# A change to a kernel

A Trainium2 kernel in raw Bass. Each change is traced through the code before it is run; then its result is given, and at the end why.

## The inputs

From the reference program:

~~~python
D_MODEL = 1024
BATCH = 1
SEQ = 256
DEPTH = 2
DEC_BATCH = 8
DEC_SEQ = 1
PAST_LEN = 2048
PAGE_SIZE = 128
POOL_WIDTH = D_MODEL // 2
POOL_WINDOWS = (2, 4, 8, 16)
POOL_GROUPS = len(POOL_WINDOWS)
POOL_GROUP_DIM = POOL_WIDTH // POOL_GROUPS
POOL_BUF = max(POOL_WINDOWS) - 1
RET_HEADS = 8
RET_HEAD_DIM = 64
RET_WIDTH = RET_HEADS * RET_HEAD_DIM
RET_CHUNK = 128
ROPE_THETA = 10000.0
MIX_WIDTH = POOL_WIDTH + RET_WIDTH
IN_WIDTH = POOL_WIDTH + 4 * RET_WIDTH
D_FF = 2816
N_EXPERTS = 8
TOP_K = 2
D_FF_EXPERT = 1408
N_DENSE = (DEPTH + 1) // 2
N_MOE = DEPTH // 2
PLE_DIM = 256
NORM_EPS = 1e-6
kernel_name = "hymba_pool_retention_moe_step"
_drawn_inputs = setup_inputs
def setup_inputs(seed: int = 0) -> dict:
    key = jax.random.key(seed)
    ks = jax.random.split(key, 24)
    f32 = jnp.float32
    nrm = lambda k, s, sc: jax.random.normal(k, s, f32) * sc
    return {
        "x_prompt": nrm(ks[0], (BATCH, SEQ, D_MODEL), 1.0),
        "x_sample": nrm(ks[1], (DEC_BATCH, DEC_SEQ, D_MODEL), 1.0),
        "state_pool": nrm(ks[2], (DEPTH, DEC_BATCH, POOL_BUF, POOL_WIDTH), 1.0),
        "state_ret": nrm(ks[3], (DEPTH, DEC_BATCH, RET_HEADS, RET_HEAD_DIM, RET_HEAD_DIM), 0.5),
        "p_prompt": nrm(ks[4], (DEPTH, BATCH, SEQ, PLE_DIM), 1.0),
        "p_sample": nrm(ks[5], (DEPTH, DEC_BATCH, DEC_SEQ, PLE_DIM), 1.0),
        "norm1": 1.0 + nrm(ks[6], (DEPTH, D_MODEL), 0.05),
        "w_in": nrm(ks[7], (DEPTH, D_MODEL, IN_WIDTH), D_MODEL ** -0.5),
        "w_pool": nrm(ks[8], (DEPTH, POOL_GROUPS, POOL_GROUP_DIM, POOL_GROUP_DIM), POOL_GROUP_DIM ** -0.5),
        "pool_scale": 1.0 + nrm(ks[9], (DEPTH, POOL_WIDTH), 0.1),
        "w_o": nrm(ks[10], (DEPTH, MIX_WIDTH, D_MODEL), MIX_WIDTH ** -0.5),
        "norm2": 1.0 + nrm(ks[11], (DEPTH, D_MODEL), 0.05),
        "ffn_w_gate": nrm(ks[12], (N_DENSE, D_MODEL, D_FF), D_MODEL ** -0.5),
        "ffn_w_up": nrm(ks[13], (N_DENSE, D_MODEL, D_FF), D_MODEL ** -0.5),
        "ffn_w_down": nrm(ks[14], (N_DENSE, D_FF, D_MODEL), D_FF ** -0.5),
        "moe_router": nrm(ks[15], (N_MOE, D_MODEL, N_EXPERTS), D_MODEL ** -0.5),
        "moe_w_gate": nrm(ks[16], (N_MOE, N_EXPERTS, D_MODEL, D_FF_EXPERT), D_MODEL ** -0.5),
        "moe_w_up": nrm(ks[17], (N_MOE, N_EXPERTS, D_MODEL, D_FF_EXPERT), D_MODEL ** -0.5),
        "moe_w_down": nrm(ks[18], (N_MOE, N_EXPERTS, D_FF_EXPERT, D_MODEL), D_FF_EXPERT ** -0.5),
        "w_ple": nrm(ks[19], (DEPTH, PLE_DIM, D_MODEL), PLE_DIM ** -0.5),
        "w_ple_gate": nrm(ks[20], (DEPTH, D_MODEL, D_MODEL), D_MODEL ** -0.5),
        "final_norm": 1.0 + nrm(ks[21], (D_MODEL,), 0.05),
    }
def setup_inputs(seed=0):
    import zlib
    import numpy as np
    out = dict(_drawn_inputs(seed))
    spreads = {}
    factors = {}
    for name, (base, spread) in spreads.items():
        noise = np.random.default_rng([zlib.crc32(name.encode()), seed]).standard_normal(out[name].shape)
        drawn = base * np.exp(spread * noise) if base else spread * noise
        out[name] = __import__('jax').numpy.asarray(drawn.astype(out[name].dtype))
    for name, factor in factors.items():
        out[name] = (out[name] * factor).astype(out[name].dtype)
    return out
~~~

## The kernel

This version passes the check below. Parts that the changes do not touch are left out, as marked.

~~~python
from contextlib import ExitStack
import numpy as np
import concourse.bass as bass
from concourse import mybir
F32 = mybir.dt.float32
F32R = mybir.dt.float32r
I32 = mybir.dt.int32
ALU = mybir.AluOpType
ACT = mybir.ActivationFunctionType
AX_X = mybir.AxisListType.X
P = 128
D = 1024
DC = D // P
NP = 256
NS = 8
T = NP + NS
# ... lines 17 to 29 left out
CAP = 96
# ... lines 31 to 39 left out
CONST = {}
_at = 0
for _name, _n in (("mean", P), ("eps", 1), ("ident", P), ("hmean", P), ("upper", P), ("gap", 7),
# ... lines 43 to 49 left out
def constants():
# ... lines 51 to 57 left out
    put("mean", np.full((P, P), 1.0 / D, f))
# ... lines 59 to 224 left out
SQUARES_AT = {1: 0, 3: 8, 4: 16, 6: 24}
GAIN = {0: 0, 1: 2, 3: 1}
# ... lines 227 to 270 left out
def program(nc, t):
    with ExitStack() as ctx:
        at = [16512]
        def place(name, shape, dt=F32, offset=None):
            n = 4 * int(np.prod(shape[1:]))
            if offset is None:
                offset = at[0]
                at[0] += (n + 31) // 32 * 32
            return nc.alloc_sbuf_tensor_at(name, list(shape), dt, offset=offset)
        def sem(name):
            return ctx.enter_context(nc.semaphore(name))
# ... lines 282 to 292 left out
        gains = place("gains", [P, 5, DC])
        pscale = place("pscale", [P, DEPTH, PC])
        ssum = place("ssum", [P, T])
        sq = place("sq", [P, 2, T])
        rstd = place("rstd", [P, T])
# ... lines 298 to 318 left out
        warm = place("warm", [1, 1])
# ... lines 320 to 350 left out
        selr = moe("selr", [P, 3, NE], F32R)
        upperr = moe("upperr", [P, P], F32R)
        onesr = moe("onesr", [P, 1], F32R)
        trow = moe("trow", [P, T])
        m1, m2, kx, dm, w1, w2 = (moe(n, [P, 3]) for n in ("m1", "m2", "kx", "dm", "w1", "w2"))
        rs = moe("rs", [P, 3])
        vals = moe("vals", [P, 3, VALS])
        rgv = moe("rgv", [P, 3, 2, VALS], F32R)
        rgs = moe("rgs", [P, 2, 2, VALS])
        lgs = moe("lgs", [NE, T])
        over1 = moe("over1", [P, 1])
        flag = moe("flag", [1, 1], I32)
        empty = moe("empty", [P, 2])
        spare = moe("spare", [P, 1])
        from_row, to_row = moe("from_row", [P, 2, 2], I32), moe("to_row", [P, 2, 2], I32)
        pickT = moe("pickT", [P, T], F32R)
        hid = moe("hid", [P, FE])
        xeh = moe("xeh", [P, DC, 2, CAP], F32R)
        assert cur[0] <= mix_at, (cur[0], mix_at)
        xel = moe("xel", [P, DC, 2, CAP], F32R)
        pick = moe("pick", [P, 3, 2, CAP], F32R)
        hh = moe("hh", [P, 14, CAP], F32R)
        hl = moe("hl", [P, 14, CAP], F32R)
        assert cur[0] <= mix_at + 8 * DC * T, (cur[0], mix_at)
        dead = 16512 + 4 * CONST["cos"][0]
        assert CONST["zeta"][0] - CONST["cos"][0] >= 2 * D
        yh = place("yh", [P, D], F32R, dead)
        yl = place("yl", [P, D], F32R, dead + 4 * D)
        ys = [place(f"ys{a}", [P, D], F32, dead + 4 * a * D) for a in range(2)]
        owt = place("owt", [P, 2, EC * P], F32, arena)
        ohid = place("ohid", [P, EC, T], F32, arena + 8 * EC * P)
        assert 8 * EC * P + 4 * EC * T <= 8 * 3 * D
        osg = place("osg", [P, T], F32, dead)
# ... lines 384 to 389 stand in the diff
        hi_ready, lo_ready, unit_used = sem("hi_ready"), sem("lo_ready"), sem("unit_used")
        x_in, gains_in, top_in = [sem(f"x_in{i}") for i in range(4)], sem("gains_in"), sem("top_in")
        first_in, const_in, layer_in = sem("first_in"), sem("const_in"), sem("layer_in")
        first_hi, first_lo, first_sq, first_sums = sem("first_hi"), sem("first_lo"), sem("first_sq"), sem("first_sums")
        still = sem("still")
        pool_kept, state_out, y_out = sem("pool_kept"), sem("state_out"), sem("y_out")
        acc_full, acc_free = sem("acc_full"), sem("acc_free")
        side_full, side_free = sem("side_full"), sem("side_free")
        part_hi, part_lo, sq_ready, ss_added = sem("part_hi"), sem("part_lo"), sem("sq_ready"), sem("ss_added")
        std_ready = sem("std_ready")
        zeroed, cosed, roped, silu_g = sem("zeroed"), sem("cosed"), sem("roped"), sem("silu_g")
        s_decayed, s_ready, qm_ready = sem("s_decayed"), sem("s_ready"), sem("qm_ready")
        qkp_ready, vsm_ready = sem("qkp_ready"), sem("vsm_ready")
        qxi_ready, wsummed, d_ready = sem("qxi_ready"), sem("wsummed"), sem("d_ready")
        osq_ready, og_ready, stdv_ready = sem("osq_ready"), sem("og_ready"), sem("stdv_ready")
        mix_hi, mix_lo = sem("mix_hi"), sem("mix_lo")
        silu_f, scaled_f, f_hi, f_lo = sem("silu_f"), sem("scaled_f"), sem("f_hi"), sem("f_lo")
        ple_hi, ple_lo, ge_ready, gated = sem("ple_hi"), sem("ple_lo"), sem("ge_ready"), sem("gated")
        upper_ready, moe_zeroed, hg_ready = sem("upper_ready"), sem("moe_zeroed"), sem("hg_ready")
        dm_ready, sig_ready, routed, rowstd = sem("dm_ready"), sem("sig_ready"), sem("routed"), sem("rowstd")
        xt_hi, y_ready, trow_in = sem("xt_hi"), sem("y_ready"), sem("trow_in")
        pick_ready, rgv_ready, rg_full, rg_ready = sem("pick_ready"), sem("rgv_ready"), sem("rg_full"), sem("rg_ready")
        ga_full, xe_hi, xe_lo = sem("ga_full"), sem("xe_hi"), sem("xe_lo")
        sgate_ready, hid_ready = sem("sgate_ready"), sem("hid_ready")
# ... lines 414 to 419 stand in the diff
        xt_out, xg_in, rows_ready = sem("xt_out"), [sem("xg_in0"), sem("xg_in1")], sem("rows_ready")
        sum_clear, sum_added, sum_in = sem("sum_clear"), sem("sum_added"), sem("sum_in")
        swapped, v_out, vb_in = [sem("swapped0"), sem("swapped1")], sem("v_out"), [sem("vb_in0"), sem("vb_in1")]
        kv_ready, sbd_ready = sem("kv_ready"), sem("sbd_ready")
        o_mh, o_ml = sem("o_mh"), sem("o_ml")
        dve_step, pool_step = sem("dve_step"), sem("pool_step")
        def C(name, rows=P):
            a, n = CONST[name]
            return const[0:rows, a:a + n]
        ident, mean = C("ident"), C("mean")
        decay = C("decay").rearrange("p (a c n) -> p a c n", a=2, c=RC)
        xi = C("xi").rearrange("p (c n) -> p c n", c=RC)
        wsel = C("wsel", NS * BUF).rearrange("p (g b) -> p g b", g=PC)
        def side_bank(l, name):
            if name == "over":
                return 7
            return 4 + (SIDE[l, name] - (SIDE[1, "tr0"] if l == 1 and name in LAST[1] else 0)) % 4
        def chunk_full(eng, n):
            by_unit, count = CHUNK_FULL[n]
            eng.wait_ge(unit_used if by_unit else acc_full, count)
        def h_final(eng, stage, m):
            if stage == 0:
                eng.wait_ge(gains_in, 16)
                eng.wait_ge(x_in[m // 2], 16)
            else:
                if stage == 5:
                    eng.wait_ge(h_added, DC * (NE - BY_DMA) + m + 1)
                    return
                if stage in (3, 6):
                    eng.wait_ge(gated, DC * (stage == 6) + m + 1)
                    return
                first = {1: A_WO[0], 2: A_PLE[0] - DC, 4: A_WO[1]}[stage]
                eng.wait_ge(acc_free, first + m + 1)
        def unit_raw(u):
# ... lines 454 to 476 left out
        def _(sp):
# ... lines 478 to 549 left out
            for j in range(4):
                sp.wait_ge(y_ready, 2 * j + 2)
# ... lines 552 to 554 left out
        def _(pe):
# ... lines 556 to 641 left out
                                       row_ready if m == 0 else None)
                            mm.then_inc(acc_full if m < w - 1 else unit_used, 1)
            def ple_chunks(l, chunks):
                u = U_EMB[l]
                pe.wait_ge(lo_ready, u + 1)
                pe.wait_ge(ple_lo, l + 1)
                for m in chunks:
                    chunk(A_PLE[l] + m, A_PLE[l] + m, u, 2, D, m, ph, pl).then_inc(acc_full if m < DC - 1 else unit_used, 1)
            def logits(chunks):
                i = SIDE[1, "lg"]
                pe.wait_ge(side_free, i - 3)
                for c in chunks:
                    pe.wait_ge(hg_ready, c + 1)
                    mm = pe.matmul(bank[side_bank(1, "lg")][0:NE, 0:T], wr[:, c, :], hg[:, c, :], start=(c == 0), stop=(c == DC - 1))
                return mm
            def state_products(l, b):
                pe.wait_ge(s_decayed, RC * (l + 1))
                pe.wait_ge(qm_ready, 2 * (l + 1))
                for s in range(NS):
                    for c in range(RC):
                        a = 2 * (s * RC + c)
                        mm = pe.matmul(b[0:HD, a:a + 2], S[:, s, c, :], qm[:, s, c, :], start=True, stop=True)
                return mm
            def side_step(l, name):
                i = SIDE[l, name]
                if i >= 4:
                    pe.wait_ge(side_free, i - 3)
                b = bank[side_bank(l, name)]
                if name in ("norm1", "norm2"):
                    pe.wait_ge(first_in, 16)
                    if l + i == 0:
                        for c in range(4):
                            pe.wait_ge(first_sums, c + 1)
                            mm = pe.matmul(b[:, 0:T], mean, first[:, 2 * c, :], start=(c == 0), stop=(c == 3))
# ... lines 676 to 684 stand in the diff
                elif name[:2] in ("kt", "vt"):
                    blk = int(name[2])
                    if name[0] == "k":
                        pe.wait_ge(roped, 2 * (l + 1))
                    else:
                        pe.wait_ge(acc_free, A_MIX[l] + 12)
                    for c in range(RC):
                        src = qk[:, 1, c, :] if name[0] == "k" else v[:, c, :]
                        mm = pe.transpose(b[:, c * P:(c + 1) * P], src[:, blk * CH:(blk + 1) * CH], ident)
                elif name == "vs":
                    pe.wait_ge(const_in, 64)
                    pe.wait_ge(acc_free, A_MIX[l] + 12)
                    for c in range(RC):
                        mm = pe.transpose(b[0:NS, c * P:(c + 1) * P], v[:, c, NP:T], ident)
                elif name[:2] == "sc":
                    pe.wait_ge(side_free, i + 1 - 3)
                    blk = int(name[2]) * CH
                    pe.wait_ge(roped, 2 * (l + 1))
                    for c in range(RC):
                        for hp in range(2):
                            rows = slice(hp * HD, (hp + 1) * HD)
                            mm = pe.matmul(bank[side_bank(l, f"{name[:3]}{hp}")][:, c * CH:(c + 1) * CH],
                                           qk[rows, 1, c, blk:blk + CH], qk[rows, 0, c, blk:blk + CH], start=True, stop=True)
                            if c == RC - 1 and hp == 0:
                                mm.then_inc(side_full, 1)
                elif name == "win":
                    pe.wait_ge(layer_in, 64 * (l + 1))
                    for g in range(PC):
                        mm = pe.matmul(b[:, g * NS:(g + 1) * NS], buf[:, g * P:(g + 1) * P], wsel[:, g, :],
                                       start=True, stop=True)
                elif name == "S":
                    pe.wait_ge(side_free, SIDE[l, "kt1"] + 1)
                    for blk in range(2):
                        for c in range(RC):
# ... lines 719 to 775 left out
                elif name == "rt":
                    pe.wait_ge(ss_added, SQUARES_AT[4] + DC)
                    for j, w in BLK:
                        mm = pe.matmul(b[0:w, j:j + 1], ssum[:, j * P:j * P + w], mean[:, 0:1], start=True, stop=True)
                elif name[:2] == "tr":
# ... lines 781 to 783 left out
                    for c in range(4):
                        mm = pe.transpose(b[0:w, c * P:(c + 1) * P], hg[:, 4 * half + c, j * P:j * P + w], ident)
                elif name == "pos":
# ... lines 787 to 789 left out
                    ones = onesr[:, :].to_broadcast([P, P])
# ... lines 791 to 961 left out
            def over_expert(e):
                pe.wait_ge(o_done, e * OVER_DVE + 1)
                for j, w in BLK:
                    mm = pe.matmul(bank[2][:, j * P:j * P + w], ocol[0:w, j:j + 1].to_broadcast([w, P]),
                                   ident[0:w, 0:w], start=True, stop=True)
                mm.then_inc(o_used, 1)
                with pe.Fori(0, EC) as i:
# ... lines 969 to 971 left out
                    for a in range(2):
                        for k in range(DC):
                            mm = pe.matmul(bank[a][:, 0:T], owt[:, a, k * P:(k + 1) * P], hg[:, k, :],
# ... lines 975 to 983 left out
            for l in range(DEPTH):
# ... lines 985 to 1029 left out
                else:
                    overflow = experts()
                    with pe.If(overflow > 0):
                        pe.wait_ge(h_added, DC * (NE - BY_DMA + 1))
                        pe.matmul(bank[3][:, 0:T], mean, ssum[:, :], start=True, stop=True).then_inc(o_mean, 1)
                        pe.wait_ge(o_norm, 1 + DC)
                        with pe.Fori(0, NE) as e:
                            over_expert(e)
                        pe.wait_ge(o_ml, DC)
                if l == 0:
                    ple_chunks(0, range(DC))
                for j in range(4):
                    if l and j == 0:
                        two_chunks(U_PLE[1] + 1, A_PLE[1] + 8, mh, ml, PARTS_AT[5])
                    else:
                        unit_pair(U_PLE[l] + 1 + j, A_PLE[l] + 8 + 2 * j, mh, ml, (part_lo, PARTS_AT[2]) if j == 0 else None)
            side_step(DEPTH, "norm1")
        @block.scalar
        def _(act):
            def hi(u):
                i = LANDING[u]
                act.wait_ge(raw_landed[i % LANDINGS], 16 * (i // LANDINGS + 1))
                if HIGH_LAST[u] >= 0:
                    act.wait_ge(unit_used, HIGH_LAST[u] + 1)
                act.activation(unit_hi(u), unit_raw(u), ACT.Copy).then_inc(hi_ready, 1)
            def ahead(u):
                if u + AHEAD < N_UNITS:
                    hi(u + AHEAD)
            def part(stage, m):
                dst = xh if stage in GAIN else mh
                scale = gains[:, GAIN[stage], m:m + 1] if stage in GAIN else 1.0
                act.activation(dst[:, m, :], h[:, m, :], ACT.Copy, scale=scale).then_inc(part_hi, 1)
            def square(stage, m):
                n = SQUARES_AT[stage] + m
# ... lines 1064 to 1069 stand in the diff
                    part(stage, m)
                square(stage, m)
            def finish_pair(stage, first):
                for m in (first, first + 1):
                    h_final(act, stage, m)
                    if stage in PARTS_AT:
                        part(stage, m)
                for m in (first, first + 1):
                    square(stage, m)
            def token_hi(i):
                j, half = divmod(i, 2)
                w = BLK[j][1]
                act.wait_ge(side_full, FULL[1, f"tr{i}"])
                if j == 2:
                    act.wait_ge(moe_zeroed, 2)
                act.activation(xth[0:w, j, half * 512:(half + 1) * 512], bank[side_bank(1, f"tr{i}")][0:w, :],
                               ACT.Copy).then_inc(xt_hi, 1)
            def gate(l, m):
                n = A_PLE[l] + 8 + m
                chunk_full(act, n)
                if DC * l + m >= 2:
                    act.wait_ge(ge_ready, DC * l + m - 1)
                act.activation(sgp[:, m % 2, :], bank[n % 4][:, 0:T], ACT.Sigmoid).then_inc(acc_free, 1)
            def emb_out(m):
                chunk_full(act, A_PLE[1] + m)
                act.activation(esb[1][:, m, :], bank[(A_PLE[1] + m) % 4][:, 0:T], ACT.Copy).then_inc(acc_free, 1)
            def norm(l, name):
                act.wait_ge(first_in, 16)
                act.wait_ge(side_full, FULL[l, name])
                i = SIDE[l, name] % 4
                act.activation(rstd[:, :], bank[4 + i][:, 0:T], ACT.Sqrt, bias=C("eps")).then_inc(std_ready, 1)
            def silu_g_part(l, c):
                act.wait_ge(acc_free, A_MIX[l] + 16 + c + 1)
                act.activation(sg[:, c, :], sg[:, c, :], ACT.Silu).then_inc(silu_g, 1)
            def feed_forward():
                for half in range(2):
                    n = Count(half)
                    for i, (kind, c, w, a, _) in enumerate(PART):
# ... lines 1108 to 1110 left out
                        for m in range(w):
# ... lines 1112 to 1114 left out
                            elif kind == "up":
                                act.wait_ge(acc_free, n.chunk + (a + m + 1))
                                act.activation(fh[:, c + m, :], hv[:, m, :], ACT.Copy).then_inc(f_hi, 1)
# ... lines 1118 to 1120 left out
            def gathered(p, i, b):
                act.wait_ge(ga_full, STEPS_IN * p + i + 1)
                if p == 0:
                    act.activation(xeh[:, 2 * i:2 * i + 2, :, :].rearrange("p c a s -> p (c a s)"), b[:, 0:4 * CAP],
                                   ACT.Copy).then_inc(xe_hi, 1)
                else:
                    act.activation(xeh[:, i % 2 * 4:i % 2 * 4 + 4, i // 2, :],
                                   b[:, 0:4 * CAP].rearrange("p (c s) -> p c s", c=4), ACT.Copy).then_inc(xe_hi, 1)
            def hid_hi(e, s, b):
# ... lines 1130 to 1132 left out
                act.activation(hh[:, at:at + n, :].rearrange("p c s -> p (c s)"), b[:, 0:n * CAP],
                               ACT.Copy).then_inc(hh_ready, 1)
            def silu_gate(e):
                act.wait_ge(rg_ready, e // 2 + 1)
                act.wait_ge(unit_used, U_FF[1] + MOE_AT["gu", e] + GU_UNITS - 2)
                for s, (lo, n) in enumerate(STEPS):
                    act.activation(hid[0:CAP, lo:lo + n], bank[s][0:CAP, 0:n], ACT.Silu,
                                   scale=rgs[0:CAP, e // 2 % 2, e % 2, 0:1]).then_inc(sgate_ready, 1)
            def y_out_hi(e):
# ... lines 1142 to 1145 left out
                for half in range(2):
                    act.activation(dst[0:CAP, half * 512:(half + 1) * 512], bank[y_bank(e) + half][0:CAP, :], ACT.Copy,
                                   scale=rgs[0:CAP, e // 2 % 2, e % 2, 1 + e:2 + e]).then_inc(y_hi, 1)
            def experts():
                for i in range(2):
                    gathered(0, i, bank[6 + i])
                for kind, e in PHASES:
                    for i in range(GU_UNITS if kind == "gu" else DOWN):
                        split_next(U_FF[1] + MOE_AT[kind, e] + i)
                        if kind == "gu":
                            if e == 0 and i in FIRST_GATHER_AFTER:
                                g = FIRST_GATHER_AFTER[i]
                                gathered(0, g, bank[6 + g % 2])
                                if g == STEPS_IN - 1:
                                    act.wait_ge(dm_ready, 1)
                                    act.activation(w1[:, :], dm[:, :], ACT.Sigmoid)
                                    act.activation(w2[:, :], dm[:, :], ACT.Sigmoid, scale=-1.0).then_inc(sig_ready, 1)
# ... lines 1163 to 1176 left out
                for m in range(DC):
                    h_final(act, 5, m)
                    part(5, m)
            def hi_half(u, half):
                act.wait_ge(raw_landed[LANDING[u]] if u or half else top_in, 16)
                act.activation(unit_half(whi, u, half, HIGH_AT), unit_half(raw, u, half),
                               ACT.Copy).then_inc(hi_ready if half else first_hi, 1)
            act.dma_start(gains[:, :, :], t["gains"]).then_inc(gains_in, 16)
# ... lines 1185 to 1187 left out
            act.activation(rstd[0:1, 0:1], sq[0:1, 0, 0:1], ACT.Sqrt)
            hi_half(0, 0)
            for m in range(DC):
                h_final(act, 0, m)
# ... lines 1192 to 1198 left out
            for l in range(DEPTH):
                for j in range(10):
# ... lines 1201 to 1203 left out
                    if j == 7:
                        act.wait_ge(layer_in, 64 * (l + 1))
                        for c in range(RC):
                            act.activation(S[:, :, c, :], S[:, :, c, :], ACT.Copy,
                                           scale=C("gamma")[:, c:c + 1]).then_inc(s_decayed, 1)
# ... lines 1209 to 1211 left out
                for half in range(2):
                    act.wait_ge(vb_in[half], 32 * (l + 1))
                    act.wait_ge(roped, 2 * (l + 1))
                    for b in range(NS // 2):
                        for c in range(RC):
                            at = NP + NS // 2 * half + b
                            ins = act.activation(vb[half][:, b, c, :], vb[half][:, b, c, :], ACT.Copy, scale=qk[:, 1, c, at:at + 1])
# ... lines 1219 to 1223 left out
                for g in range(PC):
                    act.wait_ge(side_full, FULL[l, f"wp{g}"])
                    act.activation(mh[:, g, :], bank[side_bank(l, f"wp{g}")][:, 0:T], ACT.Copy,
                                   scale=pscale[:, l, g:g + 1]).then_inc(mix_hi, 1)
                silu_g_part(l, 3)
                act.activation(warm[:, :], C("eps", 1), ACT.Sqrt)
                act.wait_ge(side_full, FULL[l, "va"])
                act.activation(rvar[:, :], bank[side_bank(l, "va")][:, 0:T], ACT.Sqrt, bias=C("eps")).then_inc(stdv_ready, 1)
                for c in range(RC):
                    act.wait_ge(side_free, SIDE[l, f"rb{c}"] + 1)
                    act.activation(mh[:, PC + c, :], og[:, c, :], ACT.Copy).then_inc(mix_hi, 1)
                act.wait_ge(s_ready, 2 * (l + 1))
                act.activation(ph[:, :, :].rearrange("p a n -> p (a n)"), pin[:, :, :].rearrange("p a n -> p (a n)"),
                               ACT.Copy).then_inc(ple_hi, 1)
                for j in range(4):
# ... lines 1239 to 1242 left out
                    if l and j == 2:
                        act.wait_ge(state_out, 128)
                        act.activation(upperr[:, :], C("upper"), ACT.Copy).then_inc(upper_ready, 1)
# ... lines 1246 to 1249 left out
                if l:
                    for m in range(2):
                        emb_out(m)
                    token_hi(5)
                    act.wait_ge(side_full, FULL[1, "rt"])
                    act.wait_ge(moe_zeroed, 5)
                    b = bank[side_bank(1, "rt")]
                    act.activation(rs[:, 0:2], b[:, 0:2], ACT.Sqrt, bias=C("eps")).then_inc(rowstd, 1)
                    act.activation(rs[0:NS, 2:3], b[0:NS, 2:3], ACT.Sqrt, bias=C("eps", NS)).then_inc(rowstd, 1)
                    for m in range(2, 6):
                        emb_out(m)
                    for i in (1, 3):
                        token_hi(i)
                    for m in range(6, DC):
                        emb_out(m)
                    experts()
                    act.wait_ge(side_free, SIDE_MOE)
                    with act.If(act.value_load(flag[0:1, 0:1], min_val=0, max_val=2 * T) > 0):
                        act.wait_ge(o_mean, 1)
                        act.activation(rstd[:, :], bank[3][:, 0:T], ACT.Sqrt, bias=C("eps")).then_inc(o_std, 1)
                        with act.Fori(0, NE) as e:
                            for i in range(EC):
                                act.wait_ge(o_used, e * OVER_PE + (i + 2))
                                act.activation(osg[:, :], bank[0][:, 0:T], ACT.Silu).then_inc(o_silu, 1)
                        act.wait_ge(o_done, NE * OVER_DVE)
                        for m in range(DC):
                            act.activation(mh[:, m, :], h[:, m, :], ACT.Copy).then_inc(o_mh, 1)
                else:
                    feed_forward()
                    for m in range(DC):
                        h_final(act, 2, m)
                        part(2, m)
                if l == 0:
                    ahead(U_PLE[l])
                for j in range(4):
                    gate(l, 2 * j)
# ... lines 1286 to 1297 stand in the diff
            steps = 0
            def step(ins):
                nonlocal steps
                steps += 1
                ins.then_inc(dve_step, 1)
                dve.wait_ge(dve_step, steps)
            def lo(u):
                dve.wait_ge(hi_ready, u + 1)
                dve.tensor_tensor(unit_lo(u), unit_raw(u), unit_hi(u).bitcast(F32), ALU.subtract).then_inc(lo_ready, 1)
            def ahead(u):
                if u + AHEAD < N_UNITS:
                    lo(u + AHEAD)
            def finish(stage, m):
                n = PARTS_AT[stage] + m
                dve.wait_ge(part_hi, n + 1)
                if stage in GAIN:
                    dve.scalar_tensor_tensor(out=xl[:, m, :], in0=h[:, m, :], scalar=gains[:, GAIN[stage], m:m + 1],
                                             in1=xh[:, m, :].bitcast(F32), op0=ALU.mult,
                                             op1=ALU.subtract).then_inc(part_lo, 1)
                else:
                    dve.tensor_tensor(ml[:, m, :], h[:, m, :], mh[:, m, :].bitcast(F32), ALU.subtract).then_inc(part_lo, 1)
            def feed_forward():
                for half in range(2):
                    n = Count(half)
                    for i, (kind, c, w, a, full) in enumerate(PART):
                        lo(n.unit + i + AHEAD)
                        if i + half == 0:
                            side_step(0, "norm2")
                        for m in range(w):
                            if m < w - 1:
                                dve.wait_ge(acc_full, n.full + (full + 1))
                            else:
                                dve.wait_ge(unit_used, n.unit + (i + 1))
                            b = bank[(n.chunk + a + m) % 4][:, 0:T]
                            if kind == "gate":
                                dve.tensor_tensor(tg[:, m, :], b, rstd[:, :], ALU.mult).then_inc(acc_free, 1)
                            elif kind == "up":
                                dve.wait_ge(scaled_f, n.hidden + (c + m + 1))
                                dve.tensor_tensor(hv[:, m, :], b, tg[:, m, :], ALU.mult).then_inc(acc_free, 1)
# ... lines 1337 to 1346 left out
            def side_step(l, name):
                if name in ("norm1", "norm2"):
                    dve.wait_ge(std_ready, NORM_ORDER[l, name] + 1)
                    dve.reciprocal(rstd[:, :], rstd[:, :]).then_inc(side_free, 1)
# ... lines 1351 to 1353 left out
                if name[:2] == "kt":
                    last = dve.tensor_tensor(kz[:, int(name[2]), :].rearrange("p (a d) -> p a d", a=HEADS),
                                             b[:, :].rearrange("p (a d) -> p a d", a=HEADS),
                                             C("zeta").unsqueeze(2).to_broadcast([P, HEADS, HD]), ALU.mult)
# ... lines 1358 to 1365 left out
                elif name[:2] == "sc":
                    hp = int(name[3])
                    last = dve.tensor_tensor(sc[:, hp, :, :], b[:, :].rearrange("p (c n) -> p c n", c=RC),
                                             decay[:, hp, :, :], ALU.mult)
# ... lines 1370 to 1373 left out
                elif name == "S":
# ... lines 1375 to 1381 left out
                    step(dve.tensor_tensor(s2[:, :, :], first_half, C("gchunk").unsqueeze(2).to_broadcast([P, RC, HD]), ALU.mult))
# ... lines 1383 to 1391 left out
                elif name == "qk":
                    dve.wait_ge(vsm_ready, l + 1)
                    step(dve.scalar_tensor_tensor(out=qkv[:, :, :], in0=b[:, 0:RC * NS].rearrange("p (c s) -> p c s", c=RC),
                                                  scalar=float(HD), in1=vsm[:, :, :], op0=ALU.mult, op1=ALU.mult))
# ... lines 1396 to 1399 left out
                elif name[:2] == "wp":
                    g = int(name[2])
                    dve.wait_ge(mix_hi, 8 * l + g + 1)
                    last = dve.scalar_tensor_tensor(out=ml[:, g, :], in0=b[:, 0:T], scalar=pscale[:, l, g:g + 1],
                                                    in1=mh[:, g, :].bitcast(F32), op0=ALU.mult, op1=ALU.subtract)
# ... lines 1405 to 1412 left out
                elif name[:2] == "rb":
                    c = int(name[2])
                    dve.wait_ge(og_ready, RC * l + c + 1)
                    dve.tensor_tensor(og[:, c, :], og[:, c, :], b[:, 0:T], ALU.mult).then_inc(side_free, 1)
# ... lines 1417 to 1420 left out
            def rope(l, a):
                qs = (sg, o)[a]
                dve.wait_ge(swapped[a], 64 * (l + 1))
                step(dve.tensor_tensor(qs[:, :, :], qs[:, :, :], C("sin").unsqueeze(1).to_broadcast([P, RC, T]), ALU.mult))
# ... lines 1425 to 1430 left out
            def z_chunk(l, c):
# ... lines 1432 to 1435 left out
                if part == 1:
                    dve.scalar_tensor_tensor(out=dst, in0=bank[n % 4][:, 0:T], scalar=float(HD) ** -0.5, in1=rstd[:, :],
                                             op0=ALU.mult, op1=ALU.mult).then_inc(acc_free, 1)
                else:
                    dve.tensor_tensor(dst, bank[n % 4][:, 0:T], rstd[:, :], ALU.mult).then_inc(acc_free, 1)
            def pool_diff(l, g):
# ... lines 1442 to 1444 left out
                step(dve.tensor_tensor(wsum[:, g, PAD:2 * PAD], wsum[:, g, PAD:2 * PAD], early, ALU.mult))
                dve.scalar_tensor_tensor(out=wsum[:, g, PAD:], in0=wsum[:, g, PAD:], scalar=1.0 / WINDOWS[g],
                                         in1=upad[:, g, PAD:], op0=ALU.mult, op1=ALU.subtract).then_inc(d_ready, 1)
# ... lines 1448 to 1450 left out
            def gate_add(l, m):
                dve.wait_ge(acc_free, A_PLE[l] + 8 + m + 1)
                dve.tensor_tensor(esb[l][:, m, :], esb[l][:, m, :], sgp[:, m % 2, :], ALU.mult).then_inc(ge_ready, 1)
                dve.wait_ge(ge_ready, DC * l + m + 1)
                dve.tensor_tensor(h[:, m, :], h[:, m, :], esb[l][:, m, :], ALU.add).then_inc(gated, 1)
# ... lines 1456 to 1466 left out
            def bc(x):
                return x[:, :].unsqueeze(2).to_broadcast([P, 3, NE])
            def best(src, top, out):
                tie = C("tie").unsqueeze(1).to_broadcast([P, 3, NE])
                step(dve.tensor_reduce(top[:, :], src[:, :, :], AX_X, ALU.max))
                step(dve.tensor_tensor(r["eq"][:, :, :], src[:, :, :], bc(top), ALU.is_equal))
                step(dve.tensor_tensor(r["key"][:, :, :], r["eq"][:, :, :], tie, ALU.mult))
                step(dve.tensor_reduce(kx[:, :], r["key"][:, :, :], AX_X, ALU.max))
                step(dve.tensor_tensor(out[:, :, :], r["key"][:, :, :], bc(kx), ALU.is_equal))
            def route():
# ... lines 1477 to 1484 left out
                step(dve.scalar_tensor_tensor(out=r["lg2"][:, :, :], in0=r["one"][:, :, :], scalar=-3.0e38,
                                              in1=r["lg"][:, :, :], op0=ALU.mult, op1=ALU.add))
                best(r["lg2"], m2, r["two"])
                step(dve.tensor_tensor(r["sel"][:, :, :], r["one"][:, :, :], r["two"][:, :, :], ALU.add))
                dve.tensor_tensor(selr[:, :, :], r["sel"][:, :, :],
                                  C("valid").unsqueeze(2).to_broadcast([P, 3, NE]), ALU.mult).then_inc(routed, 1)
# ... lines 1491 to 1495 left out
                step(dve.scalar_tensor_tensor(out=r["t2"][:, :, :], in0=b[:, 0:3 * NE].rearrange("p (a n) -> p a n", a=3),
                                              scalar=1.0, in1=selr[:, :, :].bitcast(F32), op0=ALU.add, op1=ALU.mult))
# ... lines 1498 to 1502 left out
            def gates():
                step(dve.tensor_tensor(dm[:, :], m1[:, :], m2[:, :], ALU.subtract))
                dve.tensor_tensor(dm[:, :], dm[:, :], rs[:, :], ALU.mult).then_inc(dm_ready, 1)
                gate = vals[:, :, 1:1 + NE]
                dve.tensor_copy(vals[:, :, 0:1], rs[:, :].unsqueeze(2))
                dve.tensor_copy(vals[:, :, VALS - 1:VALS], C("tokid").unsqueeze(2))
                dve.wait_ge(sig_ready, 1)
                step(dve.tensor_tensor(gate, r["one"][:, :, :], bc(w1), ALU.mult))
                step(dve.tensor_tensor(r["t2"][:, :, :], r["two"][:, :, :], bc(w2), ALU.mult))
# ... lines 1512 to 1515 left out
                dve.tensor_tensor(r["over"][:, :, :], r["key"][:, :, :], gate, ALU.mult)
                dve.tensor_reduce(over1[:, :], r["key"][:, :, :].rearrange("p a n -> p (a n)"), AX_X, ALU.add).then_inc(over_ready, 1)
            def picks(p):
                dve.tensor_tensor(pick[:, :, :, :],
                                  C("iota").unsqueeze(1).unsqueeze(1).to_broadcast([P, 3, 2, CAP]),
                                  r["pos"][:, :, 2 * p:2 * p + 2].unsqueeze(3).to_broadcast([P, 3, 2, CAP]),
# ... lines 1522 to 1536 left out
            def slot_values(p, b):
# ... lines 1538 to 1551 left out
                if p < BY_DMA // 2:
                    step(dve.scalar_tensor_tensor(out=empty[0:CAP, :], in0=token, scalar=0.0,
                                                  in1=spare[0:CAP, :].to_broadcast([CAP, 2]), op0=ALU.is_equal, op1=ALU.mult))
# ... lines 1555 to 1563 left out
            def hidden(e):
                dve.wait_ge(unit_used, U_FF[1] + MOE_AT["gu", e] + GU_UNITS)
                dve.wait_ge(rg_ready, e // 2 + 1)
                for s, (lo, n) in enumerate(STEPS):
                    dve.wait_ge(sgate_ready, 3 * e + s + 1)
                    dve.scalar_tensor_tensor(out=hid[0:CAP, lo:lo + n], in0=bank[3 + s][0:CAP, 0:n],
                                             scalar=rgs[0:CAP, e // 2 % 2, e % 2, 0:1], in1=hid[0:CAP, lo:lo + n],
                                             op0=ALU.mult, op1=ALU.mult).then_inc(hid_ready, 1)
            def y_out_lo(e):
# ... lines 1573 to 1578 left out
                for half in range(2):
                    own = slice(half * 512, (half + 1) * 512)
                    dve.wait_ge(y_hi, 2 * e + half + 1)
                    dve.scalar_tensor_tensor(out=yl[0:CAP, own], in0=bank[y_bank(e) + half][0:CAP, :],
                                             scalar=rgs[0:CAP, e // 2 % 2, e % 2, 1 + e:2 + e],
                                             in1=yh[0:CAP, own].bitcast(F32),
                                             op0=ALU.mult, op1=ALU.subtract).then_inc(y_lo, 1)
# ... lines 1586 to 1632 left out
            def over_expert(e):
                dve.tensor_copy(ocol[:, :].unsqueeze(2), r["over"][:, :, bass.ds(e, 1)]).then_inc(o_done, 1)
                dve.wait_ge(o_used, e * OVER_PE + 1)
                dve.tensor_copy(orow[:, :], bank[2][:, 0:T]).then_inc(o_done, 1)
                for i in range(EC):
                    dve.wait_ge(o_silu, e * EC + (i + 1))
                    dve.tensor_tensor(ohid[:, i, :], osg[:, :], bank[1][:, 0:T], ALU.mult).then_inc(o_done, 1)
                for m in range(DC):
                    dve.wait_ge(o_used, e * OVER_PE + (EC + m + 2))
                    dve.tensor_tensor(osg[:, :], bank[0][:, 0:T], orow[:, :], ALU.mult).then_inc(o_scaled, 1)
# ... lines 1643 to 1655 left out
            for l in range(DEPTH):
                for j in range(10):
# ... lines 1658 to 1675 left out
                    if j == 6:
                        dve.tensor_tensor(qxi[:, :, :], qk[:, 0, :, CH:2 * CH], xi, ALU.mult).then_inc(qxi_ready, 1)
# ... lines 1678 to 1682 left out
                for j in range(4):
                    if l and j == 0:
                        ahead(U_WO[l] + j)
                    for m in (2 * j, 2 * j + 1):
# ... lines 1687 to 1689 left out
                        if l:
                            dve.wait_ge(acc_free, A_WO[1] + m + 1)
                            dve.tensor_scalar(hg[:, m, :], h[:, m, :], gains[:, 3, m:m + 1], None, ALU.mult).then_inc(hg_ready, 1)
# ... lines 1693 to 1697 left out
                        for i in (0, 2, 4):
                            token_lo(i)
                    if l == 0:
                        for m in (2 * j, 2 * j + 1):
                            finish(1, m)
                if l == 0:
                    feed_forward()
                else:
                    route()
                    experts()
                    with dve.If(dve.value_load(flag[0:1, 0:1], min_val=0, max_val=2 * T) > 0):
                        dve.wait_ge(o_std, 1)
                        dve.reciprocal(rstd[:, :], rstd[:, :]).then_inc(o_norm, 1)
                        dve.wait_ge(o_norm, 1)
                        for m in range(DC):
                            dve.tensor_tensor(hg[:, m, :], hg[:, m, :], rstd[:, :], ALU.mult).then_inc(o_norm, 1)
                        with dve.Fori(0, NE) as e:
                            over_expert(e)
                        for m in range(DC):
                            dve.wait_ge(o_mh, m + 1)
                            dve.tensor_tensor(ml[:, m, :], h[:, m, :], mh[:, m, :].bitcast(F32), ALU.subtract).then_inc(o_ml, 1)
                if l == 0:
                    for m in range(DC):
                        ple_out(0, m)
                        finish(2, m)
                        if m == 3:
                            ahead(U_PLE[0])
                for j in range(4):
                    gate_add(l, 2 * j)
                    if l or j < 3:
                        ahead(U_PLE[l] + 1 + j)
                    gate_add(l, 2 * j + 1)
                    if l == 0:
                        if j == 3:
# ... lines 1732 to 1741 stand in the diff
            def step(ins):
                nonlocal steps
                steps += 1
                ins.then_inc(pool_step, 1)
                pool.wait_ge(pool_step, steps)
            def add_square(stage, m):
                n = SQUARES_AT[stage] + m
                pool.wait_ge(sq_ready, n + 1)
                if m == 0:
                    pool.tensor_copy(ssum[:, :], sq[:, n % 2, :]).then_inc(ss_added, 1)
                else:
                    pool.wait_ge(ss_added, n)
                    pool.tensor_tensor(ssum[:, :], ssum[:, :], sq[:, n % 2, :], ALU.add).then_inc(ss_added, 1)
            def square_sum(stage):
                for m in range(DC):
                    add_square(stage, m)
            def feed_forward():
                for half in range(2):
                    n = Count(half)
                    for f in range(EC):
                        pool.wait_ge(silu_f, n.hidden + (f + 1))
                        pool.tensor_tensor(tg[:, f % 2, :], tg[:, f % 2, :], rstd[:, :], ALU.mult).then_inc(scaled_f, 1)
            def gather(p):
                for a in range(2):
                    pool.wait_ge(rows_ready, (1, 3, 5)[p - 1] + 1)
                    if p == 1:
                        pool.wait_ge(ga_full, STEPS_IN)
                    else:
                        pool.wait_ge(ga_full, STEPS_IN * (p - 1) + 2 * a + 2)
                    pool.indirect_dma_start(xg[a][0:CAP, :], None, tokens[:, :],
                                            bass.IndirectOffsetOnAxis(from_row[0:CAP, p % 2, a:a + 1], 0)).then_inc(xg_in[a], 16)
            def add_rows(e):
                pool.wait_ge(rows_ready, (1, 3, 5)[e // 2])
# ... lines 1775 to 1794 left out
            pool.memset(sq[:, 0, :], 0.0).then_inc(still, 1)
            for m in range(5):
                pool.wait_ge(x_in[m // 2], 16)
                pool.tensor_tensor(first[:, m, :], h[:, m, :], h[:, m, :], ALU.mult).then_inc(pool_step, 1)
# ... lines 1799 to 1804 left out
            for l in range(DEPTH):
                if l:
                    pool.wait_ge(gated, DC)
# ... lines 1808 to 1826 left out
                for a in range(2):
                    pool.wait_ge(swapped[a], 64 * (l + 1))
                    pool.tensor_tensor(qk[:, a, :, :], qk[:, a, :, :], C("cos").unsqueeze(1).to_broadcast([P, RC, T]),
                                       ALU.mult).then_inc(cosed, 1)
# ... lines 1831 to 1838 left out
                pool.tensor_tensor(qkp[:, :, :], qk[:, 0, :, NP:T], qk[:, 1, :, NP:T], ALU.mult).then_inc(qkp_ready, 1)
# ... lines 1840 to 1849 left out
                wtmp = sq[:, :, :].rearrange("p a n -> p (a n)")
# ... lines 1851 to 1878 left out
                for c in range(RC):
                    pool.wait_ge(side_free, SIDE[l, f"mu{c}"] + 1)
                    pool.wait_ge(silu_g, RC * l + c + 1)
                    pool.tensor_tensor(og[:, c, :], oc[:, c, :], sg[:, c, :], ALU.mult).then_inc(og_ready, 1)
# ... lines 1883 to 1905 left out
def kernel(**inputs):
# ... lines 1907 to 1918 left out
    arrays = {
        "x": columns(a["x_prompt"], a["x_sample"], D),
        "p": np.ascontiguousarray(np.stack([columns(a["p_prompt"][l], a["p_sample"][l], PLE) for l in range(DEPTH)], 1)),
        "gains": by_partition(np.concatenate([a["norm1"], a["norm2"], a["final_norm"][None]])),
# ... lines 1923 to 1954 left out
~~~

## The check

Each version is built for the chip and then run in the instruction-level simulator with its race detector on. The run must end, and the outputs must be finite and agree with the reference within bounds. A version can fail by a data race, a semaphore race, a deadlock, NaN or inf, wrong values, a read of memory that it has not written, or a refusal by the build. The simulator fills memory that was never written with NaN and refuses most reads of bytes that still belong to an earlier tile.

## Change 1, to the kernel above

~~~diff
--- before.py
+++ after.py
@@ -384,6 +384,8 @@
         orow = place("orow", [P, T], F32, dead + 4 * 512)
         ocol = place("ocol", [P, 3], F32, dead + 8 * 512)
         hg = place("hg", [P, DC, T], F32, x_at)
+        weighted = hg
+        last_sq = place("last_sq", [P, T], F32, dead)
         BLK = ((0, P), (1, P), (2, NS))
         bank = [ctx.enter_context(nc.psum_tensor(f"bank{i}", [P, 512], F32)) for i in range(8)]
         raw_landed = [sem(f"raw_landed{i}") for i in range(LANDINGS)]
@@ -414,6 +416,7 @@
         tr_full, hh_ready, hl_ready = sem("tr_full"), sem("hh_ready"), sem("hl_ready")
         y_hi, y_lo, pickt_ready, sc_full, h_added = sem("y_hi"), sem("y_lo"), sem("pickt_ready"), sem("sc_full"), sem("h_added")
         over_ready = sem("over_ready")
+        last_ready, hw_ready = sem("last_ready"), sem("hw_ready")
         o_landed = [sem("o_landed0"), sem("o_landed1")]
         o_mean, o_std, o_norm = sem("o_mean"), sem("o_std"), sem("o_norm")
         o_used, o_silu, o_done, o_scaled = sem("o_used"), sem("o_silu"), sem("o_done"), sem("o_scaled")
@@ -676,9 +679,10 @@
                     elif l == DEPTH:
                         pe.wait_ge(ss_added, SQUARES_AT[6] + DC - 2)
                         pe.matmul(b[:, 0:T], mean, ssum[:, :], start=True, stop=False)
-                        for m in (DC - 2, DC - 1):
-                            pe.wait_ge(sq_ready, SQUARES_AT[6] + m + 1)
-                            mm = pe.matmul(b[:, 0:T], mean, sq[:, m % 2, :], start=False, stop=(m == DC - 1))
+                        pe.wait_ge(sq_ready, SQUARES_AT[6] + DC - 1)
+                        pe.matmul(b[:, 0:T], mean, sq[:, (DC - 2) % 2, :], start=False, stop=False)
+                        pe.wait_ge(last_ready, 1)
+                        mm = pe.matmul(b[:, 0:T], mean, last_sq[:, :], start=False, stop=True)
                     else:
                         pe.wait_ge(ss_added, SQUARES_AT[NORM_STAGE[l, name]] + DC)
                         mm = pe.matmul(b[:, 0:T], mean, ssum[:, :], start=True, stop=True)
@@ -1064,6 +1068,8 @@
                 if n >= 2:
                     act.wait_ge(ss_added, n - 1)
                 act.activation(sq[:, n % 2, :], h[:, m, :], ACT.Square).then_inc(sq_ready, 1)
+            def weigh(m):
+                act.activation(weighted[:, m, :], h[:, m, :], ACT.Copy, scale=gains[:, 4, m:m + 1]).then_inc(hw_ready, 1)
             def finish_one(stage, m):
                 h_final(act, stage, m)
                 if stage in PARTS_AT:
@@ -1286,12 +1292,18 @@
                     ahead(U_PLE[l] + 1 + j)
                     if l and j >= 2:
                         finish_one(6, 2 * j)
+                        if j == 3:
+                            for m in range(2 * j + 1):
+                                weigh(m)
                     gate(l, 2 * j + 1)
                     if j == 3:
-                        act.activation(rstd[0:1, 0:1], rstd[0:1, 0:1], ACT.Sqrt)
+                        act.activation((warm if l else rstd)[0:1, 0:1], gains[0:1, 4, 0:1] if l else rstd[0:1, 0:1], ACT.Sqrt)
                     if not (l and j >= 2):
                         finish_one(6 if l else 3, 2 * j)
-                    finish_one(6 if l else 3, 2 * j + 1)
+                    if l == 0 or j < 3:
+                        finish_one(6 if l else 3, 2 * j + 1)
+            h_final(act, 6, DC - 1)
+            weigh(DC - 1)
             norm(DEPTH, "norm1")
         @block.vector
         def _(dve):
@@ -1732,10 +1744,13 @@
                             ahead(U_PLE[0] + 1 + j)
                         for m in (2 * j, 2 * j + 1):
                             finish(3, m)
+            dve.wait_ge(gated, 2 * DC)
+            dve.tensor_tensor(last_sq[:, :], h[:, DC - 1, :], h[:, DC - 1, :], ALU.mult).then_inc(last_ready, 1)
             side_step(DEPTH, "norm1")
-            for m in range(DC):
-                dve.scalar_tensor_tensor(out=h[:, m, :], in0=h[:, m, :], scalar=gains[:, 4, m:m + 1], in1=rstd[:, :],
-                                         op0=ALU.mult, op1=ALU.mult).then_inc(y_ready, 1)
+            dve.wait_ge(hw_ready, DC)
+            for m in range(0, DC, 2):
+                dve.tensor_tensor(h[:, m:m + 2, :], weighted[:, m:m + 2, :], rstd[:, :].unsqueeze(1).to_broadcast([P, 2, T]),
+                                  ALU.mult).then_inc(y_ready, 2)
         @block.gpsimd
         def _(pool):
             steps = 0
~~~

### Trace

1. The hunks, in order.
- Hunk 1: `weighted` becomes a second Python name for `hg` ([P, DC, T] at `x_at`). `last_sq` ([P, T], 1056 bytes) is placed at `dead`, where `yh`, `ys[0]` and `osg` also start.
- Hunk 2: two semaphores, `last_ready` and `hw_ready`.
- Hunk 3: the final mean on PE takes `sq` for m = 6 and `last_sq` for m = 7.
- Hunk 4: ACT helper `weigh(m)`, h times `gains[:, 4, m]` into `weighted`.
- Hunk 5: the ACT tail. `weigh(0..6)` goes in at j = 3, the warming Sqrt moves to `warm` in layer 1, the square of m = 7 is dropped, and `weigh(7)` follows the loop.
- Hunk 6: DVE makes `last_sq`, then four pair products replace eight single ones, each adding 2 to `y_ready`.

2. Counts of `sq_ready`. `SQUARES_AT` has 6: 24, so the squares of stage 6 are n = 24 + m. In layer 1, j = 0 and j = 1 run `finish_one` on (0,1) and (2,3). At j = 2, m = 4 comes before `gate(l, 5)` and m = 5 after it. At j = 3, only m = 6 runs, because `if l == 0 or j < 3` excludes m = 7. The last n is 30 and the last count is 31. PE waits `SQUARES_AT[6] + DC - 1` = 31 and reads `sq[:, 0, :]`; n = 30 also gives slot 0. These agree.

3. Could something still wait for count 32? The pool lines for stage 6 are left out. PE waits `ss_added` at 24 + 6 = 30, and before the change it added m = 6 and m = 7 from `sq` itself. A pool that added all eight would have overwritten `ssum` beside that read and counted them twice, so the passing version implies six adds, m = 0..5. Their last wait is 30. `square(6, 6)` waits `ss_added` at 29, which follows the add of n = 28, the previous holder of slot 0. No missing producer appears.

4. The wait cycle at the tail. ACT at j = 3 runs `gate(1, 6)`, then waits `gated` >= 8 + 7 = 15. DVE gives that after `gate_add(1, 6)`, which needs only `acc_free` from the gate just issued. ACT then weighs 0..6, runs `gate(1, 7)`, and DVE brings `gated` to 16. DVE passes `dve.wait_ge(gated, 2 * DC)`, writes `last_sq` and raises `last_ready`. PE finishes the group and raises `side_full`. ACT passes `h_final(act, 6, 7)` at 16, raises `hw_ready` to 8, runs `norm` and raises `std_ready`. DVE takes the reciprocal and then waits `hw_ready` at 8. Every wait points at work that does not depend on the waiter.

5. Reads of h. `weigh(0..6)` follows `gated` >= 15, which covers m = 6 and everything below it. `weigh(7)` follows 16. DVE reads h[7] for `last_sq` after waiting on its own completed add, which the Trainium skill asks for, since consecutive DVE instructions are not a read-after-write fence. Clean.

6. Is `hg` still needed when `weigh(0)` writes it? DVE writes it under `hg_ready`; PE reads it in `logits`, in the `tr` transposes, and in `over_expert`. Those PE reads precede the layer-1 gate chunks in PE order. The Trainium skill states that matmuls complete in program order, and ACT has waited on gate chunks through `chunk_full`. In the overflow branch DVE rewrites `hg`, PE reads it afterwards, and ACT also waits `o_done`. So earlier accesses are ordered before the overwrite.

7. Could another live tile overlap `x_at`? `hg` must survive the experts for the overflow branch, so the expert tiles and `esb[1]`, written by `emb_out` before `experts()`, cannot share its bytes. `sgp` and `mh` are used in layer 0's gates. The exact position of `xh` is left out, but if it is what `x_at` names, `part(3, m)` fills it beside those same gates, which also forces separation. No overlap can be shown.

8. Prior holders of `dead`. The first 2 * D floats of the constants from `cos` onward already share their bytes with `yh` and `yl`. PE reads of `yh` feed the sums that DVE adds into h before any layer-1 `gate_add`; the DMA experts' rows return through `sum_in` before their addition. The internal expert lines are left out, but final h depends on all those reads. `osg` is consumed in `over_expert`, whose result also enters h; its closing lines are left out. `last_sq` ends at `dead` + 1056, short of `orow` at `dead` + 2048. `sgp` cannot sit here, since layer 0's gates run while `cos` is still needed for layer 1.

9. The warming Sqrt. In layer 1 it reads `gains[0:1, 4, 0:1]`, inside [P, 5, DC], drawn around 1 with spread 0.05, so it is positive. ACT waited `gains_in` at stage 0. It writes `warm`, one element, which only ACT is printed as writing and whose value nothing printed reads. This removes a layer-1 write of `rstd`. Layer 0 keeps its old form.

10. `rstd` and the PSUM bank. ACT's final write to `rstd` follows `side_full` from PE, which follows `last_ready` from DVE, so earlier DVE uses of `rstd` are done. The group is start on `ssum`, neither flag on `sq`, stop on `last_sq`, all in one bank over the same T = 264 columns. ssum holds squares 0..5, so all eight enter the mean once.

11. The final products. `weighted[:, m:m + 2, :]` and the broadcast `rstd` are both [P, 2, T] fp32 in SBUF, the same kind of operand as `C("sin").unsqueeze(1).to_broadcast`. Value is (h·g)·rstd, the old multiplication order. The overwrite of h[m] is safe because `hw_ready` = 8 follows all `weigh` reads, and the squares precede them on ACT's FIFO. The reciprocal's completion wait, if any, lies in lines 1351 to 1353, left out; the first new product reads `rstd` at the same position as the first old one, now with a further wait between.

12. `then_inc(y_ready, 2)`. SP waits at 2, 4, 6, 8, and four increments of 2 give exactly those values, each after both chunks of its pair. Is 2 legal on a compute instruction? The Trainium skill's overview says compute semaphores go by 1. Every printed compute increment is 1, so the code gives no precedent. No builder message shows a refusal of 2, so this remains an open hazard, neither proved nor closed.

13. Space and semaphores. No SBUF is added, since both names lie over existing bytes. Two semaphores join a total that cannot be formed, because `LANDINGS` is left out.

14. Weighing. Data flow, counts and lifetimes all close on the printed lines. The riskiest new access is the write of `weighted` over `hg`, closed by `chunk_full` on PE's later gate chunks. The remaining risk is the increment of 2, a refusal if the builder enforces 1, followed by unseen lifetimes at `dead`. The forecast is a pass.

Verdict before the run: it passes the check (chance of passing: 77 in 100).

### Result

The version passed the check.

## Why change 1 passed

A near version was refused by the build:

~~~text
AssertionError: activation partition size mismatch: AP[0] has 128 partitions, AP[1] has 1 partitions
  line 1964, in kernel: program(nc, t)
  line 1052, in program: @block.scalar
  line 1236, in _: act.activation(warm[:, :], C("eps", 1), ACT.Sqrt)
~~~

From that version to this one:

~~~diff
--- before.py
+++ after.py
@@ -387,5 +387,4 @@
         weighted = hg
         last_sq = place("last_sq", [P, T], F32, dead)
-        warm = place("warm", [P, 1], F32, dead + 4 * T)
         BLK = ((0, P), (1, P), (2, NS))
         bank = [ctx.enter_context(nc.psum_tensor(f"bank{i}", [P, 512], F32)) for i in range(8)]
~~~

The easiest place to break was the name `warm`. The passing version keeps `warm = place("warm", [1, 1])`, one partition. The older line `act.activation(warm[:, :], C("eps", 1), ACT.Sqrt)` takes all of it as output, against an input of `rows=1`, so both operands have one partition.

The near version added `warm = place("warm", [P, 1], F32, dead + 4 * T)` beside `last_sq`. That rebinds the name for the older line too: its output grows to 128 partitions while `C("eps", 1)` stays at 1. The builder says so: "AP[0] has 128 partitions, AP[1] has 1 partitions". The rule, that an activation's operands must agree in partitions, comes from the message. Removing that line is the whole difference shown.

The new use, `(warm if l else rstd)[0:1, 0:1]`, is sliced to one partition and faces `gains[0:1, 4, 0:1]`, so it is legal with either shape. The rebinding also put `warm` among the constants from `cos` on, some of which, `cos` among them, layer 1 still reads; that possible hazard was not run.

The data side holds because `weighted` is overwritten only after gate chunks that follow PE's `hg` reads, and `dve.wait_ge(hw_ready, DC)` precedes the products. The pass settles nothing about the chip.

The trace in hindsight. The forecast was right. Step 9 comes nearest to the near version's fault: it takes `warm` as one element and checks its new input, but does not visit the older `warm[:, :]` line whose shape must match. Steps 2 to 6, 11 and the counts of step 12 carry the pass: `sq_ready` ends at 31, `gated` at 16, `hw_ready` at 8, and four increments of 2 meet the waits 2, 4, 6, 8. The open doubt of step 12 is settled for this build and simulator only: `then_inc(y_ready, 2)` was accepted; the skill's overview gives compute increments as 1. Steps 3, 7 and 8 leaned on left-out lines for the pool's adds, the place of `xh`, and the last readers of `yh` and `osg`; the run reported no fault there.

To carry over. When a change places a tile under a name already in use, check every older use of that name for partition count against the other operand, and whether its bytes are still live.
